# A change to a kernel

A Trainium2 kernel in Tile for eight cores. Each change is traced through the code before it is run; then its result is given, and at the end why.

## The reference

~~~python
import math
import jax, jax.numpy as jnp
from jax import lax
import numpy as np
D_MODEL = 2048
BATCH = 1
SEQ = 256
DEPTH = 2
HEAD_DIM = 128
N_ATTN_HEADS = D_MODEL // (2 * HEAD_DIM)
N_CONV_GROUPS = D_MODEL // (2 * HEAD_DIM)
D_ATTN = N_ATTN_HEADS * HEAD_DIM
D_CONV = N_CONV_GROUPS * HEAD_DIM
D_MIX = D_ATTN + D_CONV
D_IN = 3 * D_ATTN + 3 * D_CONV
SPLIT_POINTS = (D_ATTN, 2 * D_ATTN, 3 * D_ATTN, 3 * D_ATTN + D_CONV, 3 * D_ATTN + 2 * D_CONV)
D_FF = 4 * D_MODEL
CONV_WIDTH = 3
DILATED_CONFIGS = ((128, 1), (512, 4), (2048, 16))
BAND_BLOCK = 128
ROPE_THETA = 10000.0
DEEPNORM_ALPHA = (2 * DEPTH) ** 0.25
DEEPNORM_BETA = (8 * DEPTH) ** -0.25
MOD_SCALE = 0.1
LN_EPS = 1e-5
RMS_EPS = 1e-6
NEG_INF = -1e30
kernel_name = "hymba_dilated_attn_shortconv_deepnorm_adaln"
def _layer_norm(x, g, b):
    xf = x.astype(jnp.float32)
    mu = jnp.mean(xf, axis=-1, keepdims=True)
    var = jnp.mean(jnp.square(xf - mu), axis=-1, keepdims=True)
    y = (xf - mu) * lax.rsqrt(var + LN_EPS) * g.astype(jnp.float32) + b.astype(jnp.float32)
    return y.astype(x.dtype)
def _group_rms_norm(x, g):
    b, s, d = x.shape
    xf = x.astype(jnp.float32).reshape(b, s, d // HEAD_DIM, HEAD_DIM)
    xf = xf * lax.rsqrt(jnp.mean(jnp.square(xf), axis=-1, keepdims=True) + RMS_EPS)
    return (xf.reshape(b, s, d) * g.astype(jnp.float32)).astype(x.dtype)
def _rotary(t):
    s, dh = t.shape[2], t.shape[3]
    inv_freq = ROPE_THETA ** (-jnp.arange(0, dh, 2, dtype=jnp.float32) / dh)
    ang = jnp.arange(s, dtype=jnp.float32)[:, None] * inv_freq[None, :]
    cos = jnp.concatenate([jnp.cos(ang), jnp.cos(ang)], axis=-1)
    sin = jnp.concatenate([jnp.sin(ang), jnp.sin(ang)], axis=-1)
    tf = t.astype(jnp.float32)
    t1, t2 = jnp.split(tf, 2, axis=-1)
    rot = jnp.concatenate([-t2, t1], axis=-1)
    return (tf * cos + rot * sin).astype(t.dtype)
def _dilated_branch(q, k, v, window, dilation):
    b, h, s, dh = q.shape
    span = window // dilation
    seg = s // dilation
    nblk = -(-seg // BAND_BLOCK)
    pad = nblk * BAND_BLOCK - seg
    def to_blocks(t):
        t = t.reshape(b, h, seg, dilation, dh).transpose(0, 1, 3, 2, 4)
        t = jnp.pad(t, ((0, 0), (0, 0), (0, 0), (0, pad), (0, 0)))
        return t.reshape(b, h, dilation, nblk, BAND_BLOCK, dh)
    def with_prev(t):
        prev = jnp.pad(t[:, :, :, :-1], ((0, 0), (0, 0), (0, 0), (1, 0), (0, 0), (0, 0)))
        return jnp.concatenate([prev, t], axis=4)
    qb = to_blocks(q)
    kk = with_prev(to_blocks(k))
    vv = with_prev(to_blocks(v))
    scores = jnp.einsum('bhrnqd,bhrnkd->bhrnqk', qb, kk,
                        preferred_element_type=jnp.float32) * (dh ** -0.5)
    qi = jnp.arange(BAND_BLOCK)[:, None]
    kj = jnp.arange(2 * BAND_BLOCK)[None, :]
    dist = BAND_BLOCK + qi - kj
    band = (dist >= 0) & (dist <= span)
    has_prev = (jnp.arange(nblk)[:, None, None] > 0) | (kj[None] >= BAND_BLOCK)
    valid = band[None] & has_prev
    scores = jnp.where(valid, scores, NEG_INF)
    lse = jax.nn.logsumexp(scores, axis=-1)
    probs = jnp.exp(scores - lse[..., None])
    out = jnp.einsum('bhrnqk,bhrnkd->bhrnqd', probs, vv.astype(jnp.float32))
    out = out.reshape(b, h, dilation, nblk * BAND_BLOCK, dh)[:, :, :, :seg]
    out = out.transpose(0, 1, 3, 2, 4).reshape(b, h, s, dh)
    lse = lse.reshape(b, h, dilation, nblk * BAND_BLOCK)[..., :seg]
    lse = lse.transpose(0, 1, 3, 2).reshape(b, h, s)
    return out, lse
def _dilated_mixture(q, k, v):
    outs, lses = [], []
    for window, dilation in DILATED_CONFIGS:
        o, l = _dilated_branch(q, k, v, window, dilation)
        outs.append(o)
        lses.append(l)
    weights = jax.nn.softmax(jnp.stack(lses, axis=0), axis=0)
    return jnp.sum(weights[..., None] * jnp.stack(outs, axis=0), axis=0)
def _causal_short_conv(h, w):
    s = h.shape[1]
    hp = jnp.pad(h, ((0, 0), (CONV_WIDTH - 1, 0), (0, 0)))
    return sum(w[i] * hp[:, i:i + s] for i in range(CONV_WIDTH))
def setup_float32(seed: int = 0) -> dict:
    key = jax.random.key(0)
    ks = jax.random.split(key, 16)
    f32 = jnp.float32
    col_scale = jnp.ones((D_IN,), f32).at[2 * D_ATTN:3 * D_ATTN].set(DEEPNORM_BETA)
    return {
        "x": jax.random.normal(ks[0], (BATCH, SEQ, D_MODEL), f32),
        "c": jax.random.normal(ks[1], (BATCH, D_MODEL), f32),
        "w_in": jax.random.normal(ks[2], (DEPTH, D_MODEL, D_IN), f32) * (D_MODEL ** -0.5) * col_scale,
        "conv_w": jax.random.normal(ks[3], (DEPTH, CONV_WIDTH, D_CONV), f32) * (CONV_WIDTH ** -0.5),
        "mix_norm_g": 1.0 + 0.02 * jax.random.normal(ks[4], (DEPTH, D_MIX), f32),
        "w_out": jax.random.normal(ks[5], (DEPTH, D_MIX, D_MODEL), f32) * (D_MIX ** -0.5) * DEEPNORM_BETA,
        "w_mod": jax.random.normal(ks[6], (DEPTH, D_MODEL, 6 * D_MODEL), f32) * (D_MODEL ** -0.5) * MOD_SCALE,
        "b_mod": 0.01 * jax.random.normal(ks[7], (DEPTH, 6 * D_MODEL), f32),
        "ln1_g": 1.0 + 0.02 * jax.random.normal(ks[8], (DEPTH, D_MODEL), f32),
        "ln1_b": 0.01 * jax.random.normal(ks[9], (DEPTH, D_MODEL), f32),
        "w_ff1": jax.random.normal(ks[10], (DEPTH, D_MODEL, D_FF), f32) * (D_MODEL ** -0.5) * DEEPNORM_BETA,
        "w_ff2": jax.random.normal(ks[11], (DEPTH, D_FF, D_MODEL), f32) * (D_FF ** -0.5) * DEEPNORM_BETA,
        "ln2_g": 1.0 + 0.02 * jax.random.normal(ks[12], (DEPTH, D_MODEL), f32),
        "ln2_b": 0.01 * jax.random.normal(ks[13], (DEPTH, D_MODEL), f32),
    }
def reference_float32(x, c, w_in, conv_w, mix_norm_g, w_out, w_mod, b_mod,
              ln1_g, ln1_b, w_ff1, w_ff2, ln2_g, ln2_b):
    b, s, _ = x.shape
    cond = jax.nn.silu(c)
    def heads(t):
        return t.reshape(b, s, N_ATTN_HEADS, HEAD_DIM).transpose(0, 2, 1, 3)
    for l in range(DEPTH):
        mod = cond @ w_mod[l] + b_mod[l]
        sh1, sc1, g1, sh2, sc2, g2 = jnp.split(mod[:, None, :], 6, axis=-1)
        u = x * (1.0 + sc1) + sh1
        proj = u @ w_in[l]
        q, k, v, gate_b, gate_c, h_in = jnp.split(proj, SPLIT_POINTS, axis=-1)
        attn = _dilated_mixture(_rotary(heads(q)), _rotary(heads(k)), heads(v))
        attn = attn.transpose(0, 2, 1, 3).reshape(b, s, D_ATTN).astype(x.dtype)
        conv = gate_b * _causal_short_conv(gate_c * h_in, conv_w[l])
        mixed = _group_rms_norm(jnp.concatenate([attn, conv], axis=-1), mix_norm_g[l])
        x = _layer_norm(DEEPNORM_ALPHA * x + (1.0 + g1) * (mixed @ w_out[l]), ln1_g[l], ln1_b[l])
        u = x * (1.0 + sc2) + sh2
        ff = jnp.square(jax.nn.relu(u @ w_ff1[l])) @ w_ff2[l]
        x = _layer_norm(DEEPNORM_ALPHA * x + (1.0 + g2) * ff, ln2_g[l], ln2_b[l])
    return x
_drawn_inputs = setup_float32
def setup_float32(seed=0):
    import zlib
    import numpy as np
    out = dict(_drawn_inputs(seed))
    spreads = {}
    factors = {'mix_norm_g': 5.493, 'ln1_b': 3.199, 'ln2_b': 3.284}
    for name, (base, spread) in spreads.items():
        noise = np.random.default_rng([zlib.crc32(name.encode()), seed]).standard_normal(out[name].shape)
        drawn = base * np.exp(spread * noise) if base else spread * noise
        out[name] = __import__('jax').numpy.asarray(drawn.astype(out[name].dtype))
    for name, factor in factors.items():
        out[name] = (out[name] * factor).astype(out[name].dtype)
    return out
def setup_inputs():
    return {k: jnp.asarray(v).astype(jnp.bfloat16) for k, v in setup_float32(0).items()}
def reference(**inputs):
    out = reference_float32(**{k: v.astype(jnp.float32) for k, v in inputs.items()})
    return jax.tree.map(lambda v: v.astype(jnp.bfloat16), out)
~~~

## The kernel

This version passes the check below. Parts that the changes do not touch are left out, as marked.

~~~python
import math
import numpy as np
import concourse.bass as bass
from concourse import mybir
BF = mybir.dt.bfloat16
F32 = mybir.dt.float32
ALU = mybir.AluOpType
ACTF = mybir.ActivationFunctionType
ALL8 = ("core_a", "core_b", "hbm")
GROUPS = [list(range(8))]
D = 2048
S = 256
T = 128
L = 2
HD = 128
ALPHA = float((2 * L) ** 0.25)
LN_EPS = 1e-5
RMS_EPS = 1e-6
SCALE = HD ** -0.5
NEG = -1e30
NSLOT = 12
HOLDS = {"m00": 33, "m01": 37, "v00": 38, "r00": 78, "u00": 84, "r01": 89, "u01": 93, "m10": 108, "v10": 113, "m11": 117, "v11": 124}
MAXOUT = 4
PW = 2 * (T + 2) + 4
def input_shard_spec():
    return {
        "x": (None, None, ALL8),
        "w_in": (None, None, "core_a"),
        "mix_norm_g": (None, ALL8),
        "w_out": (None, None, ALL8),
        "ln1_g": (None, ALL8),
        "ln1_b": (None, ALL8),
        "w_ff1": (None, None, ALL8),
        "w_ff2": (None, ALL8, None),
    }
def _tables():
# ... lines 37 to 47 left out
    ident = np.eye(128)
    rot = np.zeros((128, 128))
    for j in range(64):
        rot[j + 64, j] = -1.0
        rot[j, j + 64] = 1.0
    bm_t = np.concatenate([ident, rot, cos, sin], axis=1)
    sel = np.zeros((8, 128, 4))
    for r in range(8):
        a = 1.0 if r < 4 else 0.0
        e = math.sqrt(RMS_EPS)
        sel[r] = [a, 1 - a, a * e, (1 - a) * e]
    return f.astype(np.float32), bm_t.astype(np.float32), sel.astype(np.float32)
def kernel(tc, ins, outs):
    import ml_dtypes
# ... lines 62 to 68 left out
    ET = mybir.EngineType
# ... lines 70 to 79 left out
    ):
        st1 = const.tile([20, 256], BF, name="st1")
        st2 = const.tile([16, 256], BF, name="st2")
        tb = const.tile([128, 768], BF, name="tb")
        xt = const.tile([128, 2, 256], BF, name="xt")
        selt = const.tile([128, 4], F32, name="selt")
        gb = const.tile([128, D], BF, name="gb")
        tf = const.tile([128, 384], F32, name="tf")
        nc.sync.dma_start(out=st1[0:8, :], in_=ins["c"][0, :].rearrange("(k c) -> k c", k=8))
        nc.scalar.dma_start(out=tb[:, 0:256], in_=b_dram[:, 0:256])
        bview = ins["b_mod"][:, :].flatten().rearrange("(v r c) -> v r c", v=12, r=8)
        nc.scalar.dma_start(out=st1[8:20, :].unsqueeze(1), in_=bview[:, bass.ds(pid, 1), :])
        nc.scalar.dma_start(out=xt[:], in_=ins["x"][0].rearrange("(h p) d -> p h d", p=128))
        nc.scalar.preload_act_table_set("natural_log_exp_and_others")
        for i, n in enumerate(("ln1_g", "ln1_b")):
# ... lines 95 to 100 left out
        nc.gpsimd.dma_start(out=selt[:], in_=sel_dram[bass.ds(pid * 128, 128), :])
        ident = tb[:, 0:128]
        rotm = tb[:, 128:256]
        cos = tb[:, 256:512]
        sin = tb[:, 512:768]
        bm = [tf[:, 0:128], tf[:, 128:384]]
        am, cm, esc, ebi = (selt[:, i : i + 1] for i in range(4))
        ones = const.tile([128, 128], BF, name="ones")
        nc.vector.memset(ones[:], 1.0)
        zz = const.tile([128, 512], BF, name="zz")
        nc.vector.memset(zz[:], 0.0)
        def warm(n):
            pw = pst.tile([128, 512], F32, name="st")
            for _ in range(n):
                nc.tensor.matmul(pw[:], ones[:], zz[:], start=True, stop=True)
        sgn = const.tile([128, 2], BF, name="sgn")
        nc.vector.memset(sgn[:, 0:1], -1.0 / D)
        nc.vector.memset(sgn[:, 1:2], 1.0 / D)
        epst = const.tile([128, 1], F32, name="epst")
        nc.vector.memset(epst[:], LN_EPS)
        nc.gpsimd.memset(gb[:], 0.0)
        rcp = [const.tile([128, 128], BF, name="rcp%d" % h) for h in range(2)]
        abp = [const.tile([128, 2, 128], BF, name="abp%d" % i) for i in range(3)]
        for a in (*rcp, *abp):
            nc.vector.memset(a[:], 0.0)
        identf = const.tile([128, 128], F32, name="identf")
        nc.vector.tensor_copy(identf[:], ident)
        prm1 = const.tile([128, 2, 20], F32, name="prm1")
        prm2 = const.tile([128, 2, 16], F32, name="prm2")
        def params(stage, prm, n):
            pt0 = pst.tile([128, 2, n], BF, name="st")
            for t in range(2):
                nc.tensor.transpose(pt0[:, t, :], stage[:, t * 128 : (t + 1) * 128], ident[0:n, 0:n])
            nc.vector.tensor_copy(prm[:], pt0[:])
        params(st1, prm1, 20)
        ex = const.tile([128, 2, 8], F32, name="ex")
# ... lines 137 to 139 left out
        cond = const.tile([128, 8, 2], BF, name="cond")
        nc.vector.tensor_tensor(
            cond[:].rearrange("p k t -> p t k"), ex[:], prm1[:, :, 0:8], op=ALU.mult
        )
        def lnp(i, l):
            return prm2[:, :, 2 * i + l]
        ubuf, vbuf, mbuf, rbuf = {}, {}, {}, {}
        for h in range(2):
            ubuf[h] = comm.tile([128, 8, PW], BF, name="uall%d" % h)
            mbuf[h] = comm.tile([128, 8, 2 * T], BF, name="mall%d" % h)
            rbuf[h] = comm.tile([128, 8, 2 * T], BF, name="rall%d" % h)
            vbuf[h] = comm.tile([128, 8, PW], BF, name="vall%d" % h)
        shared = [b[:] for b in (*ubuf.values(), *vbuf.values(), *mbuf.values(), *rbuf.values())]
        chain = []
        sync_dep = mybir.DependencyInfo(mybir.DependencyClass.Sync, mybir.DependencyReason.DATA)
        pace = [MAXOUT]
        def stream(dst, src, after=None):
            d = nc.sync.dma_start(out=dst, in_=src)
            if len(chain) >= pace[0]:
                tc.add_manual_dep(d.ins, chain[-pace[0]].ins.name, sync_dep, reason="pace")
            if after is not None:
                tc.add_manual_dep(d.ins, after.ins.name, sync_dep, reason="yield to an exchange")
            chain.append(d)
        plan = []
        count = [0, 0]
        class Weights:
            def __init__(self, src, k):
                self.src, self.k, self.v = src, k, None
                n = k // 4
                for a in range(4):
                    plan.append((self, a * n, (a + 1) * n))
                self.end = len(plan)
            def __getitem__(self, i):
                pump(self.end)
                return self.v[i]
        def extra(dst, src):
            plan.append((None, dst, src))
            count[1] += 1
        def pump(n, after=None):
            while count[0] < n:
                w, a, b = plan[count[0]]
                count[0] += 1
                if w is None:
                    stream(a, b)
                    continue
                if w.v is None:
                    t = wp.tile([128, 4096], BF, name="w")
                    w.v = t[:].rearrange("p (k c) -> p k c", k=w.k)
                stream(w.v[:, a:b], w.src[:, a:b], after)
                after = None
        def hold(key, op):
            if key in HOLDS:
                n = HOLDS[key] + count[1]
                assert count[0] <= n, (key, count[0], n)
                pump(n)
                pump(n + 1, op)
        def load_mod(l, v):
            src = ins["w_mod"][l].rearrange("(k p) (v c) -> p k v c", p=128, v=6)
            return Weights(src[:, :, v, bass.ds(pid * 256, 256)], 16)
        def load_in(l, s):
            src = ins["w_in"][l].rearrange("(k p) (s c) -> p k s c", p=128, s=3)
            return Weights(src[:, :, s, bass.ds((pid % 4) * 256, 256)], 16)
        def load_out(l):
            return Weights(ins["w_out"][l].rearrange("(k p) c -> p k c", p=128), 16)
        def load_ff1(l, j):
            src = ins["w_ff1"][l].rearrange("(k p) c -> p k c", p=128)
            return Weights(src[:, :, j * 256 : (j + 1) * 256], 16)
        def load_ff2(l, j):
            src = ins["w_ff2"][l].rearrange("(k p) c -> p k c", p=128)
            return Weights(src[:, :, j * 512 : (j + 1) * 512], 8)
        W = {}
# ... lines 211 to 230 left out
        modt = const.tile([128, L, 6, 2], F32, name="modt")
        def mod_vec(l, v, wv):
            pm = pst.tile([128, 2], F32, name="st")
            for t in range(2):
                for k in range(16):
                    nc.tensor.matmul(
                        pm[:, t : t + 1],
                        wv[:, k, t * 128 : (t + 1) * 128],
                        cond[:, k // 2, k % 2 : k % 2 + 1],
                        start=k == 0,
                        stop=k == 15,
                    )
            m = modt[:, l, v, :]
            b = prm1[:, :, 8 + l * 6 + v]
            if v in (1, 2, 4, 5):
                nc.vector.scalar_tensor_tensor(m, pm[:], 1.0, b, op0=ALU.add, op1=ALU.add)
            else:
                nc.vector.tensor_tensor(m, pm[:], b, op=ALU.add)
        fold = const.tile([128, L, 2, 4, 2], F32, name="fold")
        def fold_a(l, which, sc):
            g, b = lnp(2 * which, l), lnp(2 * which + 1, l)
            f = fold[:, l, which]
            nc.vector.tensor_tensor(f[:, 0, :], g, sc, op=ALU.mult)
            nc.vector.tensor_tensor(f[:, 1, :], b, sc, op=ALU.mult)
            nc.vector.tensor_scalar(f[:, 2, :], g, ALPHA, None, op0=ALU.mult)
            nc.vector.tensor_scalar(f[:, 3, :], b, ALPHA, None, op0=ALU.mult)
        def fold_b(l, which, sh):
            f = fold[:, l, which]
            nc.vector.tensor_tensor(f[:, 1, :], f[:, 1, :], sh, op=ALU.add)
        xres = [const.tile([128, 2, T], F32, name="xres%d" % h) for h in range(2)]
        kT = const.tile([128, 2, S], BF, name="kT")
        vT = const.tile([128, 2, 2, T], BF, name="vT")
        pc = const.tile([128, 2, 2 + S], BF, name="pc")
        nc.vector.memset(pc[:], 0.0)
        wd = const.tile([128, L, 3, 2, 128], BF, name="wd")
        hT = [const.tile([128, 8, T], BF, name="hT%d" % h) for h in range(2)]
        abr = const.tile([128, 4, 256], BF, name="abr")
        def conv_diag(l):
            for i in range(3):
                for g in range(2):
                    nc.scalar.activation(
                        wd[:, l, i, g], ident, ACTF.Identity,
                        scale=prm2[:, g, 10 + 3 * l + i : 11 + 3 * l + i],
                    )
        with tc.collective(replica_groups=GROUPS, shared_outs=shared, sems=20) as cc:
            sems = iter(cc.sems)
            def allgather(dst, src):
                r = next(sems)
                inc = cc.remote_dma_broadcast_einops(
                    dst[:].bitcast(F32), src[:].bitcast(F32), remote_sem=r, repeat="R p f -> S p R f"
                )
                cc.wait_inc(r, inc, acquire=[dst[:]])
            def alltoall(dst, src):
                r = next(sems)
                inc = cc.remote_dma_broadcast_einops(
                    dst[:], src[:], remote_sem=r, rearrange="R p S f -> S p R f"
                )
                cc.wait_inc(r, inc, acquire=[dst[:]])
            def moving(buf, k, n):
                o = (k % 2) * (T + 2)
                return buf[:, k // 2, o : o + n]
            def proj_mm(ps, w, buf, part, n, more):
                for k in range(8 * part, 8 * part + 8):
                    for g in range(2):
                        nc.tensor.matmul(
                            ps[:, g, 0:n],
                            w[:, k, g * 128 : (g + 1) * 128],
                            moving(buf, k, n),
                            start=k == 0 and g == 0,
                            stop=k == 15 and g == 1 and not more,
                        )
            def ab_copy(ps, s):
                nc.vector.tensor_copy(abp[s % 3][:, :, 0:2], ps[:, :, T : T + 2])
            def ab_rows(s):
                pt = pst.tile([128, 2, 128], BF, name="st")
                for g in range(2):
                    nc.tensor.transpose(pt[:, g, :], abp[s % 3][:, g, :], ident)
                nc.scalar.activation(
                    abr[:, s, :], pt[:].rearrange("p g c -> p (g c)"), ACTF.Identity
                )
            def rank2(ps, s, rows):
                for g in range(2):
                    nc.tensor.matmul(
                        ps[:, g, 0:T],
                        abr[:, s, g * 128 : (g + 1) * 128],
                        rows[:],
                        start=False,
                        stop=g == 1,
                    )
            def rank2_apart(ps, s, rows):
                pc2 = patt.tile([128, 2, T], F32, name="att")
                for g in range(2):
                    nc.tensor.matmul(
                        pc2[:, g], abr[:, s, g * 128 : (g + 1) * 128], rows[:], start=True, stop=True
                    )
                cr = work.tile([128, 2, T], F32, name="cr")
                nc.scalar.activation(cr[:], pc2[:], ACTF.Identity)
                t1 = work.tile([128, 2, T], F32, name="t1")
                nc.vector.tensor_tensor(t1[:], ps[:, :, 0:T], cr[:], op=ALU.add)
                return t1
            def ln_send(ps, gate, f, h, dst, extra=True):
                z = half.tile([128, 2, T], F32, name="z%d" % h)
                zb = half.tile([128, 2, T], BF, name="zb%d" % h)
                zq = half.tile([128, 2, T], BF, name="zq%d" % h)
                for t in range(2):
                    nc.vector.scalar_tensor_tensor(
                        z[:, t, :], ps[:, t, :], gate[:, t : t + 1], xres[h][:, t, :],
                        op0=ALU.mult, op1=ALU.add,
                    )
                    nc.scalar.activation(zq[:, t], z[:, t], ACTF.Square)
                nc.vector.tensor_copy(zb[:], z[:])
                return [None, z, zb, zq, f, extra]
            def ln_scale(st, h):
                _, z, _, _, f, extra = st
                us = half.tile([128, PW], BF, name="us%d" % h)
                uv = us[:, 0 : 2 * T + 4].rearrange("p (t c) -> p t c", t=2)
                for t in range(2):
                    nc.vector.tensor_scalar(
                        uv[:, t, 0:T], z[:, t, :], f[:, 0, t : t + 1], None, op0=ALU.mult
                    )
                if extra:
                    nc.vector.tensor_copy(uv[:, :, T:], f[:, 0:2, :].rearrange("p i t -> p t i"))
                else:
                    nc.vector.memset(uv[:, :, T:], 0.0)
                st[0] = us
            def ln_stats(st, dst, key):
                us, z, zb, zq, _, _ = st
                pz = pst.tile([128, 2], F32, name="st")
                for i, a in enumerate((zb, zq)):
                    for t in range(2):
                        nc.tensor.matmul(
                            pz[:, i : i + 1], a[:, t, :], sgn[:, i : i + 1], start=t == 0, stop=t == 1
                        )
                op = nc.vector.tensor_copy(us[:, 2 * T + 4 :].bitcast(F32), pz[:])
                hold(key, op)
                allgather(dst, us)
                return z
            def ln_recv(dst, key):
                cols = half.tile([128, 4], F32, name="cols" + key)
                s2 = cols[:, 2:4]
                nc.vector.tensor_reduce(
                    out=s2,
                    in_=dst[:, :, 2 * T + 4 :].bitcast(F32).rearrange("p r i -> p i r"),
                    axis=mybir.AxisListType.X,
                    op=ALU.add,
                )
                var = work.tile([128, 2], F32, name="var")
                nc.vector.scalar_tensor_tensor(
                    var[:, 0:1], s2[:, 0:1], s2[:, 0:1], s2[:, 1:2], op0=ALU.mult, op1=ALU.subtract
                )
                nc.vector.tensor_scalar(var[:, 0:1], var[:, 0:1], -1.0, 0.0, op0=ALU.mult, op1=ALU.max)
                rc = rcp[int(key[1])]
                nc.vector.tensor_copy(rc[:, 0:1], s2[:, 0:1])
                nc.scalar.activation(var[:, 1:2], var[:, 0:1], ACTF.Ln, bias=epst[:])
                nc.scalar.activation(rc[:, 1:2], var[:, 1:2], ACTF.Exp, scale=0.5)
                nc.scalar.activation(cols[:, 0:1], var[:, 1:2], ACTF.Exp, scale=-0.5)
                return rc, cols
            def ln_rows(rc, key):
                pt = pst.tile([128, T], BF, name="st")
                nc.tensor.transpose(pt[:], rc[:], ident)
                rows = half.tile([128, T], BF, name="rows" + key)
                nc.scalar.activation(rows[:], pt[:], ACTF.Identity)
                return rows
            def ln_bcast(cols, key):
                pb = pst.tile([128, 2, T], F32, name="st")
                for i in range(2):
                    nc.tensor.transpose(
                        pb[:, i, :], cols[:, 2 * i : 2 * i + 1].broadcast_to([128, 128]), identf[:]
                    )
                bc = half.tile([128, 2, T], F32, name="bc" + key)
                nc.scalar.activation(bc[:], pb[:], ACTF.Identity)
                return bc
            def new_xres(z, bc, f, h):
                rb = bc[:, 0].unsqueeze(1).broadcast_to([128, 2, T])
                nb = bc[:, 1].unsqueeze(1).broadcast_to([128, 2, T])
                nc.gpsimd.tensor_tensor(z[:], z[:], nb, op=ALU.add)
                nc.gpsimd.tensor_tensor(z[:], z[:], rb, op=ALU.mult)
                for t in range(2):
                    nc.gpsimd.tensor_scalar(
                        xres[h][:, t, :], z[:, t, :], f[:, 2, t : t + 1], f[:, 3, t : t + 1],
                        op0=ALU.mult, op1=ALU.add,
                    )
            def attention(l, h, xb):
                cs = cos[:, h * T : (h + 1) * T].unsqueeze(1).broadcast_to([128, 2, T])
                sn = sin[:, h * T : (h + 1) * T].unsqueeze(1).broadcast_to([128, 2, T])
                qr = half.tile([128, 2, T], BF, name="qr%d" % h)
                nb = h + 1
                nk = nb * T
                for s, dst in ((0, qr[:]), (1, kT[:, :, h * T : (h + 1) * T])):
                    t1 = work.tile([128, 2, T], BF, name="t1b")
                    nc.vector.tensor_tensor(t1[:], xb[:, s], cs, op=ALU.mult)
                    t2 = work.tile([128, 2, T], BF, name="t2b")
                    nc.vector.tensor_tensor(t2[:], xb[:, s], sn, op=ALU.mult)
                    yield
                    pr = patt.tile([128, 2, T], F32, name="att")
# ... lines 426 to 430 left out
                for g in range(2):
                    pss = patt.tile([128, nk], F32, name="att")
                    nc.tensor.matmul(pss[:], qr[:, g, :], kT[:, g, 0:nk], start=True, stop=True)
                    sm = work.tile([128, 256], F32, name="sm")
                    mx = work.tile([128, 2], F32, name="mx")
# ... lines 436 to 440 left out
                    p = work.tile([128, 256], BF, name="p")
# ... lines 442 to 446 left out
                pt = half.tile([128, 2, 2, T], BF, name="pt%d" % h)
                ppt = patt.tile([128, 2, nb, T], BF, name="att")
# ... lines 449 to 452 left out
                pv = patt.tile([128, 2, T], BF, name="att")
# ... lines 454 to 459 left out
                pcv = patt.tile([128, 2, T], F32, name="att")
# ... lines 461 to 466 left out
                cv = half.tile([128, 2, T], F32, name="cv%d" % h)
# ... lines 468 to 471 left out
                po = patt.tile([128, 2, T], F32, name="att")
                pl = patt.tile([128, 2, T], F32, name="att")
                osel = half.tile([128, 2, T], F32, name="osel%d" % h)
                sq = half.tile([128, 2, T], BF, name="sq%d" % h)
                l2 = half.tile([128, 2, T], BF, name="l2%d" % h)
# ... lines 477 to 489 left out
                rr = half.tile([128, 2, T], F32, name="rr%d" % h)
                ms = half.tile([128, 2 * T], BF, name="ms%d" % h)
                pms = patt.tile([128, 2, T], F32, name="att")
# ... lines 493 to 509 left out
            for h in range(2):
                p = patt.tile([128, 2, T], BF, name="att")
# ... lines 512 to 516 left out
            for h in range(2):
                us = half.tile([128, PW], BF, name="us%d" % h)
# ... lines 519 to 538 left out
            for l in range(L):
# ... lines 540 to 543 left out
                xb = [half.tile([128, 3, 2, T], BF, name="xb%d" % h) for h in range(2)]
# ... lines 545 to 547 left out
                def sec_mm(h, s, g):
                    if g == 0:
                        pss[h, s] = pacc.tile([128, 2, T + 2], F32, name="acc")
                    proj_mm(pss[h, s], ws[s], ubuf[h], g, T + 2 if l > 0 and h == 0 else T, l > 0 and h == 1)
                def sec_out(h, s):
                    ps = pss[h, s]
                    if l == 0:
                        nc.scalar.activation(xb[h][:, s], ps[:, :, 0:T], ACTF.Identity)
                    else:
                        rb = bcs[h][:, 0].unsqueeze(1).broadcast_to([128, 2, T])
                        if h == 0:
                            src = rank2_apart(ps, s, pend[h][0])
                        else:
                            rank2(ps, s, pend[h][0])
                            src = ps[:, :, 0:T]
                        nc.vector.tensor_tensor(xb[h][:, s], src[:], rb, op=ALU.mult)
                def sec(h, s):
                    sec_mm(h, s, 0)
                    sec_mm(h, s, 1)
                    sec_out(h, s)
                def A():
                    next(att[0])
                def B():
                    next(att[1])
                def recv(h):
                    pend[h] = ln_recv(ubuf[h], "u%d" % h)
                def rows(h):
                    pend[h] = (ln_rows(pend[h][0], "u%d" % h), pend[h][1])
                    bcs[h] = ln_bcast(pend[h][1], "u%d" % h)
                def recv(h):
                    pend[h] = ln_recv(ubuf[h], "u%d" % h)
                def rows(h):
                    pend[h] = (ln_rows(pend[h][0], "u%d" % h), pend[h][1])
                    bcs[h] = ln_bcast(pend[h][1], "u%d" % h)
                def M(v):
                    mod_vec(l, v, wm[v])
                def out_mm(h, ps, t):
                    for k in range(16):
                        nc.tensor.matmul(
                            ps[:, t, :],
                            wo[:, k, t * 128 : (t + 1) * 128],
                            mbuf[h][:, k // 2, (k % 2) * T : (k % 2 + 1) * T],
                            start=k == 0,
                            stop=k == 15,
                        )
# ... lines 593 to 691 left out
                po = pacc.tile([128, 2, T], F32, name="acc")
# ... lines 693 to 712 left out
                def out_b1():
                    po = pacc.tile([128, 2, T], F32, name="acc")
                    out_mm(1, po, 0)
                    out_mm(1, po, 1)
                    st = ln_send(po, modt[:, l, 2], f1, 1, vbuf[1])
                    ln_scale(st, 1)
                    return st
                def out_b2(st):
                    zf[1] = ln_stats(st, vbuf[1], "v%d1" % l)
                if l == 0:
                    nc.gpsimd.dma_start(out=gb[0:1, :], in_=ins["ln2_g"][L - 1 : L, :])
                    nc.gpsimd.dma_start(out=gb[1:2, :], in_=ins["ln2_b"][L - 1 : L, :])
                pf = {}
                rws, bcf = {}, {}
                def f_mm(h, j, g):
                    if g == 0:
                        pf[h, j] = pacc.tile([128, 2, T + 2], F32, name="acc")
                    proj_mm(pf[h, j], w1[j], vbuf[h], g, T + 2 if h == 0 else T, h == 1)
                def f_out(h, j):
                    ps = pf[h, j]
                    if h == 0:
                        src = rank2_apart(ps, j, rws[h][0])
                    else:
                        rank2(ps, j, rws[h][0])
                        src = ps[:, :, 0:T]
                    r = work.tile([128, 2, T], F32, name="r")
                    rb = bcf[h][:, 0].unsqueeze(1).broadcast_to([128, 2, T])
                    nc.vector.scalar_tensor_tensor(
                        r[:], src[:], 0.0, rb, op0=ALU.max, op1=ALU.mult
                    )
                    nc.scalar.activation(hT[h][:, 2 * j : 2 * j + 2, :], r[:], ACTF.Square)
                def f_recv(h):
                    rws[h] = ln_recv(vbuf[h], "v%d" % h)
                def f_rows(h):
                    rws[h] = (ln_rows(rws[h][0], "v%d" % h), rws[h][1])
                    bcf[h] = ln_bcast(rws[h][1], "v%d" % h)
# ... lines 749 to 753 left out
                if l == 0:
                    order = [(h, j) for j in range(4) for h in range(2)]
                else:
                    order = [(h, j) for h in range(2) for j in range(4)]
                b_at = order.index((1, 0))
                for i, (h, j) in enumerate(order):
                    f_mm(h, j, 0)
                    if i == (2 if l else 0):
                        out_b2(stb)
                    if i == b_at and l == 0:
                        f_recv(1)
                    if i > 0:
# ... lines 766 to 777 left out
                    if i > 0:
                        f_out(*order[i - 1])
                    if l > 0 and i == 1:
                        stb = out_b1()
                f_out(*order[-1])
                new_xres(zf[0], bcf[0], f1, 0)
                new_xres(zf[1], bcf[1], f1, 1)
                if not last:
                    conv_diag(l + 1)
                fs = [half.tile([128, 8, 2 * T], BF, name="fs%d" % h) for h in range(2)]
                def g_mm(h, j):
                    ps = pacc.tile([128, 4, T], F32, name="acc")
                    for k in range(8):
                        for i in range(4):
                            nc.tensor.matmul(
                                ps[:, i, :],
                                w2[j][:, k, i * 128 : (i + 1) * 128],
                                hT[h][:, k, :],
                                start=k == 0 and i == 0,
                                stop=k == 7 and i == 3,
                            )
                    op = nc.scalar.activation(
                        fs[h][:, 2 * j : 2 * j + 2, :].rearrange("p s f -> p (s f)"),
                        ps[:].rearrange("p i f -> p (i f)"),
                        ACTF.Identity,
                    )
                    if j == 3:
                        hold("r%d%d" % (l, h), op)
                f2 = fold[:, l, 1]
                def reduce_send(h, l=l, f2=f2):
                    ps = pacc.tile([128, 2, T], F32, name="acc")
                    for r in range(8):
                        nc.tensor.matmul(
                            ps[:].rearrange("p t f -> p (t f)"), ident, rbuf[h][:, r, :],
                            start=r == 0, stop=r == 7,
                        )
                    return ln_send(ps, modt[:, l, 5], f2, h, ubuf[h], extra=l < L - 1)
                if last:
                    mod_vec(l, 5, wm5)
                    nc.vector.tensor_copy(f2[:, 0, :], lnp(2, l))
                def a_send(h):
                    st = reduce_send(h)
                    ln_scale(st, h)
                    return st
                def finish_mm(h):
                    pys = []
                    for c in range(4):
                        py = (pacc if c % 2 else patt).tile(
                            [128, 512], F32, name="acc" if c % 2 else "att"
                        )
                        for j in range(4):
                            nc.tensor.matmul(
                                py[:, j * 128 : (j + 1) * 128], moving(ubuf[h], 4 * c + j, T), ident,
                                start=j == 0, stop=False,
                            )
                        pys.append(py)
                    return pys
                def finish(h):
                    rc, cols = ln_recv(ubuf[h], "u%d" % h)
                    yt = half.tile([128, 8, 2 * T], BF, name="fs%d" % h)
                    yt = yt[:].rearrange("p r f -> p (r f)")
                    pys = finish_mm(h)
                    rows = ln_rows(rc, "u%d" % h)
                    for c in range(4):
                        py = pys[c]
                        nc.tensor.matmul(
                            py[:], rows[:], gb[:, c * 512 : (c + 1) * 512], start=False, stop=True
                        )
                        ysl = yt[:, c * 512 : (c + 1) * 512]
                        if c % 2:
                            nc.vector.tensor_scalar(ysl, py[:], cols[:, 0:1], None, op0=ALU.mult)
                            eng = nc.sync
                        else:
                            nc.scalar.activation(ysl, py[:], ACTF.Identity, scale=cols[:, 0:1])
                            eng = nc.scalar
                        eng.dma_start(
                            out=out[0, h * T : (h + 1) * T, c * 512 : (c + 1) * 512], in_=ysl
                        )
                if last:
                    for j in range(4):
                        g_mm(0, j)
                    alltoall(rbuf[0], fs[0])
                    g_mm(1, 0)
                    g_mm(1, 1)
                    st = a_send(0)
                    g_mm(1, 2)
                    ln_stats(st, ubuf[0], "u10")
                    g_mm(1, 3)
                    alltoall(rbuf[1], fs[1])
                    finish(0)
                    st = a_send(1)
                    ln_stats(st, ubuf[1], "u11")
                    warm(8)
                    finish(1)
                else:
                    for j in range(4):
                        g_mm(0, j)
                    alltoall(rbuf[0], fs[0])
                    mod_vec(l, 5, wm5)
                    mod_vec(l + 1, 1, wm1)
                    fold_a(l, 1, modt[:, l + 1, 1])
# ... lines 879 to 889 left out
~~~

## The check

Each version is built for the chip and then run in the instruction-level simulator with its race detector on. The run must end, and the outputs must be finite and agree with the reference within bounds. A version can fail by a data race, a semaphore race, a deadlock, NaN or inf, wrong values, a read of memory that it has not written, or a refusal by the build. The simulator fills memory that was never written with NaN and refuses most reads of bytes that still belong to an earlier tile. Tile gives a tile its slot at its first write; tiles of one tag take their slots in the order in which the code first writes them, while other ready work may be reordered; a deadlock over slots is found when the kernel is built. The race detector takes semaphore waits and drains, with what follows from them, as order. Queue order serves between TensorE's matmuls and transposes, except in the row-tile case below; on another engine it does not order a compute instruction's write after an earlier compute instruction's read, whatever the distance. It also counts as data races, when nothing orders them, two engines on one PSUM bank and 32-partition quadrant, reads included; two matmuls from different row tiles of one tiling mode into one bank and quadrant; and two Pool instructions in which different Q7 cores both read or both write the same 16 partitions, the cores being counted from each operand's start partition. A wait on an engine's compute instruction covers its earlier compute instructions. Most reads of SBUF or PSUM bytes last written under another tensor's name are refused, padding included.

## Change 1, to the kernel above

~~~diff
--- before.py
+++ after.py
@@ -19,7 +19,7 @@
 SCALE = HD ** -0.5
 NEG = -1e30
 NSLOT = 12
-HOLDS = {"m00": 33, "m01": 37, "v00": 38, "r00": 78, "u00": 84, "r01": 89, "u01": 93, "m10": 108, "v10": 113, "m11": 117, "v11": 124}
+HOLDS = {"m00": 33, "m01": 37, "v00": 38, "r00": 78, "u00": 84, "r01": 89, "u01": 93, "m10": 108, "v10": 113, "m11": 117, "v11": 124, "x1": 136}
 MAXOUT = 4
 PW = 2 * (T + 2) + 4
 def input_shard_spec():
@@ -51,6 +51,9 @@
         rot[j + 64, j] = -1.0
         rot[j, j + 64] = 1.0
     bm_t = np.concatenate([ident, rot, cos, sin], axis=1)
+    tok = np.arange(128) // 8
+    bs = (tok[:, None] == tok[None, :]) / D
+    f = np.concatenate([f, bs], axis=1)
     sel = np.zeros((8, 128, 4))
     for r in range(8):
         a = 1.0 if r < 4 else 0.0
@@ -83,8 +86,8 @@
         tb = const.tile([128, 768], BF, name="tb")
         xt = const.tile([128, 2, 256], BF, name="xt")
         selt = const.tile([128, 4], F32, name="selt")
-        gb = const.tile([128, D], BF, name="gb")
-        tf = const.tile([128, 384], F32, name="tf")
+        gb = const.tile([128, 2, 256], BF, name="gb")
+        tf = const.tile([128, 512], F32, name="tf")
         nc.sync.dma_start(out=st1[0:8, :], in_=ins["c"][0, :].rearrange("(k c) -> k c", k=8))
         nc.scalar.dma_start(out=tb[:, 0:256], in_=b_dram[:, 0:256])
         bview = ins["b_mod"][:, :].flatten().rearrange("(v r c) -> v r c", v=12, r=8)
@@ -104,6 +107,7 @@
         cos = tb[:, 256:512]
         sin = tb[:, 512:768]
         bm = [tf[:, 0:128], tf[:, 128:384]]
+        bsum = tf[:, 384:512]
         am, cm, esc, ebi = (selt[:, i : i + 1] for i in range(4))
         ones = const.tile([128, 128], BF, name="ones")
         nc.vector.memset(ones[:], 1.0)
@@ -118,7 +122,6 @@
         nc.vector.memset(sgn[:, 1:2], 1.0 / D)
         epst = const.tile([128, 1], F32, name="epst")
         nc.vector.memset(epst[:], LN_EPS)
-        nc.gpsimd.memset(gb[:], 0.0)
         rcp = [const.tile([128, 128], BF, name="rcp%d" % h) for h in range(2)]
         abp = [const.tile([128, 2, 128], BF, name="abp%d" % i) for i in range(3)]
         for a in (*rcp, *abp):
@@ -149,7 +152,8 @@
             mbuf[h] = comm.tile([128, 8, 2 * T], BF, name="mall%d" % h)
             rbuf[h] = comm.tile([128, 8, 2 * T], BF, name="rall%d" % h)
             vbuf[h] = comm.tile([128, 8, PW], BF, name="vall%d" % h)
-        shared = [b[:] for b in (*ubuf.values(), *vbuf.values(), *mbuf.values(), *rbuf.values())]
+        xall = comm.tile([128, 8, 68], BF, name="xall")
+        shared = [xall[:]] + [b[:] for b in (*ubuf.values(), *vbuf.values(), *mbuf.values(), *rbuf.values())]
         chain = []
         sync_dep = mybir.DependencyInfo(mybir.DependencyClass.Sync, mybir.DependencyReason.DATA)
         pace = [MAXOUT]
@@ -280,10 +284,10 @@
                     dst[:].bitcast(F32), src[:].bitcast(F32), remote_sem=r, repeat="R p f -> S p R f"
                 )
                 cc.wait_inc(r, inc, acquire=[dst[:]])
-            def alltoall(dst, src):
+            def alltoall(dst, src, dt=BF):
                 r = next(sems)
                 inc = cc.remote_dma_broadcast_einops(
-                    dst[:], src[:], remote_sem=r, rearrange="R p S f -> S p R f"
+                    dst[:].bitcast(dt), src[:].bitcast(dt), remote_sem=r, rearrange="R p S f -> S p R f"
                 )
                 cc.wait_inc(r, inc, acquire=[dst[:]])
             def moving(buf, k, n):
@@ -720,8 +724,10 @@
                 def out_b2(st):
                     zf[1] = ln_stats(st, vbuf[1], "v%d1" % l)
                 if l == 0:
-                    nc.gpsimd.dma_start(out=gb[0:1, :], in_=ins["ln2_g"][L - 1 : L, :])
-                    nc.gpsimd.dma_start(out=gb[1:2, :], in_=ins["ln2_b"][L - 1 : L, :])
+                    for i, n in enumerate(("ln2_g", "ln2_b")):
+                        src = ins[n][L - 1, :].rearrange("(c f) -> c f", c=8)
+                        for t in range(16):
+                            nc.gpsimd.dma_start(out=gb[8 * t : 8 * t + 8, i, :], in_=src)
                 pf = {}
                 rws, bcf = {}, {}
                 def f_mm(h, j, g):
@@ -756,7 +762,22 @@
                 else:
                     order = [(h, j) for h in range(2) for j in range(4)]
                 b_at = order.index((1, 0))
+                def x_send():
+                    xs = half.tile([128, 8, 68], BF, name="xs")
+                    for hh in range(2):
+                        nc.vector.tensor_copy(
+                            xs[:, :, hh * 32 : hh * 32 + 32].rearrange("p r (j t) -> p j r t", j=2),
+                            xres[hh][:].rearrange("p j (r t) -> p j r t", r=8),
+                        )
+                    op = nc.vector.tensor_copy(
+                        xs[:, :, 64:68].bitcast(F32),
+                        modt[:, l, 5, :].unsqueeze(1).broadcast_to([128, 8, 2]),
+                    )
+                    hold("x1", op)
+                    alltoall(xall, xs, F32)
                 for i, (h, j) in enumerate(order):
+                    if last and i == 6:
+                        mod_vec(l, 5, wm5)
                     f_mm(h, j, 0)
                     if i == (2 if l else 0):
                         out_b2(stb)
@@ -779,10 +800,16 @@
                         f_out(*order[i - 1])
                     if l > 0 and i == 1:
                         stb = out_b1()
+                    if last and i == 3:
+                        new_xres(zf[0], bcf[0], f1, 0)
+                    if last and i == 5:
+                        new_xres(zf[1], bcf[1], f1, 1)
+                    if last and i == 6:
+                        x_send()
                 f_out(*order[-1])
-                new_xres(zf[0], bcf[0], f1, 0)
-                new_xres(zf[1], bcf[1], f1, 1)
                 if not last:
+                    new_xres(zf[0], bcf[0], f1, 0)
+                    new_xres(zf[1], bcf[1], f1, 1)
                     conv_diag(l + 1)
                 fs = [half.tile([128, 8, 2 * T], BF, name="fs%d" % h) for h in range(2)]
                 def g_mm(h, j):
@@ -812,63 +839,112 @@
                             start=r == 0, stop=r == 7,
                         )
                     return ln_send(ps, modt[:, l, 5], f2, h, ubuf[h], extra=l < L - 1)
-                if last:
-                    mod_vec(l, 5, wm5)
-                    nc.vector.tensor_copy(f2[:, 0, :], lnp(2, l))
                 def a_send(h):
                     st = reduce_send(h)
                     ln_scale(st, h)
                     return st
-                def finish_mm(h):
-                    pys = []
-                    for c in range(4):
-                        py = (pacc if c % 2 else patt).tile(
-                            [128, 512], F32, name="acc" if c % 2 else "att"
+                def gated(h, c, src):
+                    o = fs[h][:].rearrange("p r (j t c) -> p r j t c", j=2, t=16)[:, :, c % 2, :, c // 2]
+                    i = src.rearrange("p (r t) -> p r t", r=8)
+                    g = gate[:, 2 * (c // 2) + c % 2 : 2 * (c // 2) + c % 2 + 1]
+                    if c % 2:
+                        nc.vector.tensor_scalar(o, i, g, None, op0=ALU.mult)
+                    else:
+                        nc.scalar.activation(o, i, ACTF.Identity, scale=g)
+                def gl_mm(h, j):
+                    if j < 3:
+                        ps = pacc.tile([128, 4, T], F32, name="acc")
+                        for k in range(8):
+                            for i in range(4):
+                                nc.tensor.matmul(
+                                    ps[:, i, :], w2[j][:, k, i * 128 : (i + 1) * 128], hT[h][:, k, :],
+                                    start=k == 0 and i == 0, stop=k == 7 and i == 3,
+                                )
+                        for i in range(4):
+                            gated(h, 4 * j + i, ps[:, i, :])
+                        return
+                    for m in range(2):
+                        ps = patt.tile([128, 2, T], F32, name="att")
+                        for k in range(8):
+                            for i in range(2):
+                                nc.tensor.matmul(
+                                    ps[:, i, :],
+                                    w2[j][:, k, (2 * m + i) * 128 : (2 * m + i + 1) * 128],
+                                    hT[h][:, k, :],
+                                    start=k == 0 and i == 0, stop=k == 7 and i == 1,
+                                )
+                        for i in range(2):
+                            gated(h, 4 * j + 2 * m + i, ps[:, i, :])
+                def t_reduce(h):
+                    ps = pacc.tile([128, 256], F32, name="acc")
+                    for j in range(2):
+                        o = ps[:, j * 128 : (j + 1) * 128]
+                        nc.tensor.matmul(o, xr[:, 2 * h + j, :], ident, start=j == 0, stop=False)
+                    for j in range(2):
+                        o = ps[:, j * 128 : (j + 1) * 128]
+                        for r in range(8):
+                            nc.tensor.matmul(
+                                o, rbuf[h][:, r, j * 128 : (j + 1) * 128], ident,
+                                start=False, stop=j == 1 and r == 7,
+                            )
+                    sums = half.tile([128, 2], F32, name="sums%d" % h)
+                    sq = work.tile([128, 256], F32, name="sm")
+                    nc.vector.tensor_reduce(
+                        out=sums[:, 0:1], in_=ps[:], axis=mybir.AxisListType.X, op=ALU.add
+                    )
+                    nc.scalar.activation(sq[:], ps[:], ACTF.Square, accum_out=sums[:, 1:2])
+                    return ps, sums
+                def t_send(h, st):
+                    ps, sums = st
+                    pz = pst.tile([128, 2], F32, name="st")
+                    nc.tensor.matmul(pz[:], bsum, sums[:], start=True, stop=True)
+                    mv = half.tile([128, 2], F32, name="mv%d" % h)
+                    nc.vector.tensor_copy(mv[:], pz[:])
+                    var = work.tile([128, 2], F32, name="var")
+                    nc.vector.scalar_tensor_tensor(
+                        var[:, 0:1], mv[:, 0:1], mv[:, 0:1], mv[:, 1:2], op0=ALU.mult, op1=ALU.subtract
+                    )
+                    nc.vector.tensor_scalar(var[:, 0:1], var[:, 0:1], -1.0, 0.0, op0=ALU.mult, op1=ALU.max)
+                    nc.scalar.activation(var[:, 1:2], var[:, 0:1], ACTF.Ln, bias=epst[:])
+                    nc.scalar.activation(var[:, 1:2], var[:, 1:2], ACTF.Exp, scale=-0.5)
+                    t = work.tile([128, 256], F32, name="sm")
+                    nc.vector.scalar_tensor_tensor(
+                        t[:], ps[:], mv[:, 0:1], gb[:, 0], op0=ALU.subtract, op1=ALU.mult
+                    )
+                    y = half.tile([128, 256], BF, name="ms%d" % h)
+                    nc.vector.scalar_tensor_tensor(
+                        y[:], t[:], var[:, 1:2], gb[:, 1], op0=ALU.mult, op1=ALU.add
+                    )
+                    allgather(mbuf[h], y)
+                def store(h):
+                    dst = out[0, h * T : (h + 1) * T, :].rearrange("(r t) (c f) -> (t c) r f", r=8, c=8)
+                    for i, eng in enumerate((nc.sync, nc.scalar)):
+                        eng.dma_start(out=dst[:, 4 * i : 4 * i + 4], in_=mbuf[h][:, 4 * i : 4 * i + 4])
+                if last:
+                    gt = half.tile([128, 8, 2], F32, name="gate")
+                    nc.gpsimd.tensor_copy(gt[:], xall[:, :, 64:68].bitcast(F32))
+                    gate = gt[:].rearrange("p c j -> p (c j)")
+                    xr = half.tile([128, 4, 128], BF, name="xr")
+                    for q in range(4):
+                        nc.gpsimd.tensor_copy(
+                            xr[:, q].rearrange("p (t c) -> p t c", c=8),
+                            xall[:, :, q * 16 : q * 16 + 16].rearrange("p c t -> p t c"),
                         )
-                        for j in range(4):
-                            nc.tensor.matmul(
-                                py[:, j * 128 : (j + 1) * 128], moving(ubuf[h], 4 * c + j, T), ident,
-                                start=j == 0, stop=False,
-                            )
-                        pys.append(py)
-                    return pys
-                def finish(h):
-                    rc, cols = ln_recv(ubuf[h], "u%d" % h)
-                    yt = half.tile([128, 8, 2 * T], BF, name="fs%d" % h)
-                    yt = yt[:].rearrange("p r f -> p (r f)")
-                    pys = finish_mm(h)
-                    rows = ln_rows(rc, "u%d" % h)
-                    for c in range(4):
-                        py = pys[c]
-                        nc.tensor.matmul(
-                            py[:], rows[:], gb[:, c * 512 : (c + 1) * 512], start=False, stop=True
-                        )
-                        ysl = yt[:, c * 512 : (c + 1) * 512]
-                        if c % 2:
-                            nc.vector.tensor_scalar(ysl, py[:], cols[:, 0:1], None, op0=ALU.mult)
-                            eng = nc.sync
-                        else:
-                            nc.scalar.activation(ysl, py[:], ACTF.Identity, scale=cols[:, 0:1])
-                            eng = nc.scalar
-                        eng.dma_start(
-                            out=out[0, h * T : (h + 1) * T, c * 512 : (c + 1) * 512], in_=ysl
-                        )
-                if last:
                     for j in range(4):
-                        g_mm(0, j)
+                        gl_mm(0, j)
                     alltoall(rbuf[0], fs[0])
-                    g_mm(1, 0)
-                    g_mm(1, 1)
-                    st = a_send(0)
-                    g_mm(1, 2)
-                    ln_stats(st, ubuf[0], "u10")
-                    g_mm(1, 3)
+                    gl_mm(1, 0)
+                    st = t_reduce(0)
+                    gl_mm(1, 1)
+                    t_send(0, st)
+                    gl_mm(1, 2)
+                    gl_mm(1, 3)
                     alltoall(rbuf[1], fs[1])
-                    finish(0)
-                    st = a_send(1)
-                    ln_stats(st, ubuf[1], "u11")
-                    warm(8)
-                    finish(1)
+                    store(0)
+                    warm(6)
+                    st = t_reduce(1)
+                    t_send(1, st)
+                    store(1)
                 else:
                     for j in range(4):
                         g_mm(0, j)
~~~

### Trace

1. The diff, hunk by hunk.
 - `HOLDS` gains `"x1": 136`.
 - `_tables`: `f` gains 128 columns `bs`, a block matrix of 1/D.
 - `gb` goes from [128, 2048] to [128, 2, 256]; `tf` goes from 384 to 512 columns; `bsum` is a view of `tf`; the `gb` memset goes.
 - New `xall` [128, 8, 68] in `comm`, added to `shared`; `alltoall` gains a dtype.
 - `gb` is filled by 32 Pool DMAs of [8, 256].
 - `x_send`: tile `xs`, one more semaphore. `mod_vec(l, 5, wm5)` and both `new_xres` move into the last layer's f loop.
 - The tail: `gl_mm`/`gated`, `t_reduce`, `t_send` and `store` replace `finish`. Tags `acc`, `att`, `st`, `sm`, `var`, `ms`, `sums`, `mv`, `gate`, `xr`; buffers `mbuf` and `rbuf`.

2. Hold count. Would `assert count[0] <= n` fail at x1? Each `Weights` adds 4 plan entries. A layer has 6 mod, 3 in, 1 out, 4 ff1 and 4 ff2, which is 18 weights and 72 entries, so 144 in all. The plan order is in lines 211 to 230, left out. The old code used `wm5` before `g_mm` in the last layer, and `"v11": 124` fits ff1 ending at 124, `wm5` at 128 and ff2 at 144. Then `wv[...]` pumps to 128 at i = 6, x1 pumps to 136, and entry 137 (first of `w2[2]`) waits for the copy `op`. That copy needs modt 5, hence entries up to 128 only: no cycle. `w2[2]` is first needed after `x_send`. The unseen order is a residual risk, not a finding.

3. Semaphores. Two initial u sends, then per layer two each of m, v, r and u give 2 + 16 = 18, as far as the printed lines show. The new code drops u10 and u11, and adds two `allgather(mbuf[h], y)` and one x: 19 against `sems=20`. Each exchange has its own semaphore, so no wait can be met by another's increments.

4. `new_xres` moved. At i = 3 it needs `zf[0]` and `bcf[0]`; `f_out(0, 0)` at i = 1 already used `bcf[0]`. At i = 5 it needs `zf[1]`, set by `out_b2(stb)` at i = 2, and `bcf[1]`, used by `f_out(*order[4])` just above it. It overwrites `xres[1]`, whose last reader is `ln_send` in `out_b1` at i = 1. `z` is overwritten too; `ln_scale` read it before `ln_stats`. Both h are done before `x_send` at i = 6, and `modt[:, 1, 5]` is written at the top of that trip.

5. `xs` contents. Columns hh*32 + j*16 + t hold token r*16 + t, channel half j. hh = 0 covers 0 to 31, hh = 1 covers 32 to 63, and 64:68 as two F32 hold the gates. All 68 columns are written for all 8 r. Byte offset r*136 + 128 is a multiple of 4, so the bitcast is aligned. The exchange as F32 moves 34 words per block and keeps the bytes. `xall[:, c]` is then what core c sent, acquired by `wait_inc`.

6. Gates. `gt[:, c, j]` is core c's gate for channel c*256 + j*128 + p. `gated` takes column `2 * (c // 2) + c % 2`, which equals c, and channel block c is c*128 + p. c = 0 gives core 0, j = 0; c = 7 gives core 3, j = 1; c = 15 gives core 7, j = 1. They match.

7. `fs` coverage. Block c writes [r, t] at j = c % 2, inner index c // 2. Sixteen blocks cover 2 × 8 × 16 × 8 = 2048 columns once. For j = 3, m = 0, 1 gives c = 12 to 15. Nothing in `fs` stays unwritten before the alltoall.

8. Banks in `gated`. ACT takes even blocks and DVE odd blocks of one PSUM tile. Can they read one bank at once? The Trainium skill's PSUM page counts even reads against reads as a collision. Tile orders any two engines' accesses to one bank within a tensor, so they run in turn. The same covers `tensor_reduce` on DVE and `Square` on ACT in `t_reduce`.

9. `t_reduce` flags. One bank, columns 0:128 and 128:256. The first matmul, j = 0, has `start=True` and clears the bank's bits; j = 1 with `start=False` finds clear bits and overwrites. The 16 rbuf matmuls then add. The Trainium skill's page on PSUM gives this idiom: `first_mm` only on the first matmul in the bank, disjoint columns after. A second start never comes.

10. Layout through the transposing matmul. `xr[:, q]` is stationary [p, (t c)], `ident` moving, so the output partition is (t c) and the column is p. `xr[:, q, 8t + c] = xall[:, c, 16q + t]` with q = 2h + j. The rbuf blocks are (j t c) with c innermost, so they land alike. Column j*128 + p is channel c*256 + j*128 + p. `gb[8t + c]` holds channels c*256 onward: it matches, and t = 0 to 15 writes all 128 partitions for i = 0, 1, so the lost memset leaves no hole.

11. Statistics. `bsum` sums eight partitions of one token, divided by D, so pz is mean and mean square. `var` = mean² − E, negated, clamped at 0; Ln with `epst`, Exp with −0.5 is the inverse deviation. (ps − mean)*g, then *rstd + b, is the layer norm. `sums` columns 0 and 1 are both written before the matmul; the `Square` output `sq` is unread. Every operand is legal: one PSUM input on DVE, an fp32 matmul with fp32 operands. Lines building `f_dram` and loading `tf` are left out; whether all 512 columns are loaded rests there.

12. Remote reuse of `mbuf[h]`. Can a peer's final allgather overwrite it while `out_mm` still reads? A peer's y(h) needs rbuf(h) from every core. A core's fs(h) needs hT(h), which needs its vbuf(h), which needs its own ln_send after `out_mm(h)`. The waits chain, so the read is over. `rbuf` reuse is as in the old tail; `xall` is written once.

13. Slots. `t_reduce(0)` holds an `acc` slot across `gl_mm(1, 1)` until `t_send(0)`. The f loop already keeps two `acc` tiles live, since `f_mm` of trip i is written before `f_out` of i − 1. So `gl_mm(1, 1)` takes another slot, and `gl_mm(1, 2)` follows once one is free. `sm` goes sq, t, sq, t in order, and sq has no reader. `ms` fits: [128, 256] against [128, 2T].

14. `store`. "(r t) (c f) -> (t c) r f": t steps 2048, c steps 256 with count 8, and 8*256 = 2048, so the two merge into one step of 256 by 128. Slices of 4 r match `mbuf[h][:, 4 * i : 4 * i + 4]`. Two DMAs per h cover all 128 rows and 2048 columns, as before. Their source is acquired by the allgather's wait.

15. Space and Pool. `gb` gives back 3072 bytes; `tf` takes 512, `xall` and `xs` 1088 each, `xr` 1024, plus small tiles: under 1 KiB net for single slots. All new Pool copies start at partition 0 on every operand, in SBUF, so the cores keep their own partitions.

16. Weighing. No certain fault appears. The riskiest new access is the remote write into `mbuf[h]`, closed by `alltoall(rbuf[h], fs[h])` being awaited before `t_send`. Remaining doubt sits in the unseen plan order and `tf` load. bf16 residuals in `xs` cost little precision, about what the old bf16 exchange of the scaled rows did. The forecast is a pass.

Verdict before the run: it passes the check (chance of passing: 80 in 100).

### Result

The version passed the check.

## Why change 1 passed

A near version produced NaN or inf:

~~~text
concourse.bass_interp.WorkerFailure: Worker process crashed during simulation: 2 (exit code 1), 7 (exit code 1), 8 (exit code 1)
Worker 2 raised bass_rust.NonfiniteError: xs_2960 has 1 nan elements, 0.011488970588235293%
(The other workers' errors are in this exception's `raised`, and on stderr.)
~~~

From that version to this one:

~~~diff
--- before.py
+++ after.py
@@ -285,8 +285,8 @@
                 )
                 cc.wait_inc(r, inc, acquire=[dst[:]])
-            def alltoall(dst, src):
+            def alltoall(dst, src, dt=BF):
                 r = next(sems)
                 inc = cc.remote_dma_broadcast_einops(
-                    dst[:], src[:], remote_sem=r, rearrange="R p S f -> S p R f"
+                    dst[:].bitcast(dt), src[:].bitcast(dt), remote_sem=r, rearrange="R p S f -> S p R f"
                 )
                 cc.wait_inc(r, inc, acquire=[dst[:]])
@@ -775,5 +775,5 @@
                     )
                     hold("x1", op)
-                    alltoall(xall, xs)
+                    alltoall(xall, xs, F32)
                 for i, (h, j) in enumerate(order):
                     if last and i == 6:
~~~

The easiest place to break was the mixed tile in `x_send`. `xs` is declared `BF`, but `xs[:, :, 64:68].bitcast(F32)` puts two fp32 gate values from `modt[:, l, 5, :]` into each destination's 68 columns. The low 16 bits of an fp32 number are arbitrary; seen alone as bf16 they can have an all-ones exponent and read as NaN.

The near version sends with `alltoall(xall, xs)`, so the transfer reads bf16 elements. Its message names `xs_2960` with 1 nan element, 0.011488970588235293%. That is 1 in 8704, which is 128 × 68: one destination's slice. The passing version sends the same bytes and ends with finite outputs, so its residuals and gates are finite; the NaN element is then the low half-word of a gate.

The rule follows from the message's count of bf16 elements and from the two changed calls: the simulator refuses a non-finite value in what such a send reads, as seen in the dtype of that read. Here `alltoall(xall, xs, F32)` views the slice as 34 words. Words 32 and 33 are the real gates; words 0 to 31 each pair two bf16 residuals, and the upper residual supplies the fp32 exponent, so finite residuals give finite words. The bytes moved are the same. The receiver again reads 64:68 through `bitcast(F32)` and 0:64 as bf16.

`allgather` already used `bitcast(F32)` on both sides for tiles carrying fp32 statistics. The near version on a chip was not run.

The trace in hindsight. Step 5 came nearest: it found the gates "as two F32" and said the F32 exchange "keeps the bytes". A bf16 exchange keeps them too; what the F32 view changes is how the simulator judges them, and the trace never asked that. Step 16 named the `mbuf[h]` write as riskiest instead, so the pass was reached without closing the risk the near run exposes.

Step 2 rested on the left-out plan order, step 11 on the left-out `tf` load, step 13 on a slot count not printed, and step 3 on sends not all printed. The pass settles all four for this build, and it bears out, within the check's bounds, step 16's statement that the bf16 residuals cost little precision.

To carry over. When fp32 values are packed by bitcast into a bf16 tile that is then sent, check the dtype in which the transfer reads the tile: a low half-word seen as bf16 can be NaN to the simulator, while an F32 view stays finite if each pair's upper bf16 is finite.
